# A change to a kernel

A Trainium2 kernel in raw Bass. Each change is traced through the code before it is run; then its result is given, and at the end why.

## The inputs

From the reference program:

~~~python
D_MODEL = 1024
BATCH = 1
SEQ = 256
DEPTH = 2
NORM_EPS = 1e-6
ROPE_THETA = 500000.0
A_HEADS = 4
A_HEAD_DIM = 64
A_WIDTH = A_HEADS * A_HEAD_DIM
A_DECAY_LORA = 64
A_ICLR_LORA = 64
A_GATE_LORA = 160
A_GN_EPS = 64e-5
A_SIZES = (A_WIDTH, A_WIDTH, A_WIDTH, A_DECAY_LORA, A_ICLR_LORA, A_GATE_LORA)
A_PROJ = sum(A_SIZES)
B_HEADS = 4
B_HEAD_DIM = 64
B_WIDTH = B_HEADS * B_HEAD_DIM
B_ROT_DIM = B_HEAD_DIM // 4
B_PATTERNS = ((128, 1), (512, 4), (2048, 16))
B_BLOCK = 128
B_PROJ = 3 * B_WIDTH
C_HEADS = 4
C_NOPE_DIM = 128
C_ROPE_DIM = 64
C_V_DIM = 128
C_Q_LORA = 256
C_KV_LORA = 128
C_WIDTH = C_HEADS * C_V_DIM
C_Q_BLOCK = 128
C_PROJ = C_Q_LORA + C_KV_LORA + C_ROPE_DIM
MIX_WIDTH = A_WIDTH + B_WIDTH + C_WIDTH
P_TOTAL = A_PROJ + B_PROJ + C_PROJ
D_FF = ((8 * D_MODEL + 767) // 768) * 256
HEAD_DIM = 64
MEM_HEADS = 4
MEM_WIDTH = MEM_HEADS * HEAD_DIM
SB_HEADS = (D_MODEL - MEM_WIDTH) // (2 * HEAD_DIM)
MOBA_HEADS = SB_HEADS
SB_WIDTH = SB_HEADS * HEAD_DIM
def setup_inputs(seed=0):
    out = dict(first_inputs(seed))
    for name, value in second_inputs(seed + 1).items():
        if name != "x":
            out[name + "_2"] = value
    return out
def setup_inputs(seed=0):
    import zlib
    import numpy as np
    out = dict(_drawn_inputs(seed))
    spreads = {}
    factors = {'attn_norm_g': 2.669,
     'a_decay_up': 5.286,
     'a_k_k': 7.391,
     'a_k_a': 5.259,
     'a_ln_w': 6.452,
     'a_ln_b': 5.55,
     'c_q_norm_g': 8.0,
     'c_kv_norm_g': 8.0,
     'final_norm_g': 2.668,
     'norm_g_2': 5.115,
     'mem_norm_g_2': 8.0,
     'final_norm_g_2': 2.797}
    for name, (base, spread) in spreads.items():
        noise = np.random.default_rng([zlib.crc32(name.encode()), seed]).standard_normal(out[name].shape)
        drawn = base * np.exp(spread * noise) if base else spread * noise
        out[name] = __import__('jax').numpy.asarray(drawn.astype(out[name].dtype))
    for name, factor in factors.items():
        out[name] = (out[name] * factor).astype(out[name].dtype)
    return out
~~~

## The kernel

This version passes the check below. Parts that the changes do not touch are left out, as marked.

~~~python
import math
from contextlib import ExitStack
import numpy as np
import concourse.bass as bass
from concourse import mybir
fp32 = mybir.dt.float32
f32r = mybir.dt.float32r
i32 = mybir.dt.int32
ALU = mybir.AluOpType
ACT = mybir.ActivationFunctionType
AX = mybir.AxisListType
T, D, DEPTH, P = 256, 1024, 2, 128
NT = T // P
KT = D // P
EPS = 1e-6
THETA = 500000.0
CHUNK = 2048
HD = 64
AW = 256
# ... lines 20 to 30 left out
C_OUT = 4
S_SBQ, S_SBK, S_MBQ, S_MBK, S_MEQ, S_GATE = 0, 3, 6, 9, 12, 14
N_PT2 = 22
C_MEM = 2
C_IN2 = 14
Q_G, Q_MU, Q_W0, Q_A0, Q_KK, Q_KA, Q_RK, Q_LW, Q_LB, Q_CQ, Q_CKV, Q_GF = 0, 8, 17, 19, 21, 23, 25, 27, 29, 31, 33, 34
N_PRM = 42
# ... lines 38 to 40 left out
    at = 0
# ... lines 42 to 50 left out
def constants():
    c = {array: np.zeros((P, w), np.float32) for array, w in WIDTH.items()}
    def put(name, a):
        array, at, w = CONSTS[name]
# ... lines 55 to 75 left out
    put("lev", np.concatenate(lev, 1))
    def rotation(dim, rot):
        r = np.zeros((P, P))
# ... lines 79 to 90 left out
    d0, d1 = np.zeros((P, P)), np.zeros((P, P))
    d0[:64, :64] = eye[:64, :64]
    d1[:64, 64:] = eye[:64, :64]
    put("dup", np.concatenate([d0, d1], 1))
    put("causal", np.concatenate([np.zeros((P, P)), np.where(col <= row, 0.0, NEG)], 1))
# ... lines 96 to 100 left out
    put("dil", np.concatenate([dilated(row, col), dilated(row + P, keys)], 1))
    past0, past1 = keys > row, (col > row)
    past = np.concatenate([past0, past1], 1)
# ... lines 104 to 106 left out
    inv = np.float32(THETA) ** (-np.arange(8, dtype=np.float32) * np.float32(2.0) / np.float32(16))
    ch = p % HD
    fr = np.where(ch < 16, inv[ch % 8], 0).astype(np.float32)
    ang = (fr[:, None] * np.arange(T, dtype=np.float32)[None, :]).astype(np.float32).astype(np.float64)
    put("cos2", np.cos(ang))
    put("sin2", np.sin(ang))
    fb = (1.0 / (THETA ** (np.arange(0, 16, 2) / 16))).astype(np.float32)
    fc = (1.0 / (THETA ** (np.arange(0, 64, 2) / 64))).astype(np.float32)
    put("freq", np.stack([np.where(ch < 16, fb[ch % 8], 0), fc[ch % 32]], 1))
    return c
class Chain:
    def __init__(self, eng, sem, own):
        self.eng, self.sem, self.own, self.count = eng, sem, own, {}
# ... lines 120 to 125 left out
        self.eng.wait_ge(self.sem(name), self.count[name])
    def __call__(self, ins, name=None):
# ... lines 128 to 160 stand in the diff
    return dram[(bass.ds(layer, 1), *index)].rearrange("a p n -> p (a n)")
class Kernel:
    def __init__(self, nc, ctx, io):
        self.nc, self.ctx, self.io = nc, ctx, io
        self.sems = {}
        self.X = self.sb("x_res", [P, NT, D])
# ... lines 167 to 172 stand in the diff
        self.cst_sb = {"both": self.sb("consts_both", [P, WIDTH["both"]])}
        self.banks = [ctx.enter_context(nc.psum_tensor(f"bank{i}", [P, 512], fp32)) for i in range(8)]
    def sb(self, name, shape, dt=fp32, c=None):
        return (c or self.ctx).enter_context(self.nc.sbuf_tensor(name, shape, dt))
    def sem(self, name):
        if name not in self.sems:
            self.sems[name] = self.ctx.enter_context(self.nc.semaphore(name))
        return self.sems[name]
    def cst(self, name):
        array, at, w = CONSTS[name]
        return self.cst_sb[array][:, at:at + w]
    def clear(self):
        with self.nc.Block() as block:
            @block.sync
            def _(sp):
                numbers = [s.num for s in self.sems.values()]
                sp.sem_clear(range(min(numbers), max(numbers) + 1))
    def norm_transpose(self, pe, tag, src):
        for k in range(KT):
            for t in range(NT):
                at = (k % 2) * T + t * P
                last = self.nc.tensor.transpose(self.banks[k // 2][:, at:at + P],
                                                src[:, t, k * P:(k + 1) * P], self.cst("ident"))
            if k % 2:
                last.then_inc(self.sem(tag + "transposed"), 1)
    def norm_hi(self, act, tag, g, HI):
        for k in range(KT):
            if k % 2 == 0:
                act.wait_ge(self.sem(tag + "transposed"), k // 2 + 1)
            self.nc.scalar.activation(HI[:, k, :], self.banks[k // 2][:, (k % 2) * T:(k % 2 + 1) * T],
                                      ACT.Identity, bias=self.cst("zero"),
                                      scale=g[:, k:k + 1]).then_inc(self.sem(tag + "h_hi"), 1)
    def norm_lo(self, dve, tag, g, HI, LO):
        for k in range(KT):
            if k % 2 == 0:
                dve.wait_ge(self.sem(tag + "h_hi"), k + 2)
            self.nc.vector.scalar_tensor_tensor(
                LO[:, k, :], self.banks[k // 2][:, (k % 2) * T:(k % 2 + 1) * T], g[:, k:k + 1],
                HI[:, k, :].bitcast(fp32), ALU.mult, ALU.subtract).then_inc(self.sem(tag + "h_lo"), 1)
    def rms(self, act, tag, src, scratch, n=0):
        for t in range(NT):
            self.nc.scalar.activation(scratch, src[:, t, :], ACT.Square, bias=self.cst("zero"),
                                      accum_out=self.SS[:, n + t:n + t + 1]).then_inc(self.sem(tag + "squares"), 1)
# ... lines 216 to 235 left out
    def mm_channel(self, pe, st, i, bank, HI, LO, tag=None):
        TE = self.nc.tensor
        hi, lo = (x.rearrange("p (k j c) -> p k j c", k=KT, j=2) for x in st.slot(i))
        for j in range(2):
            o = bank[:, j * T:(j + 1) * T]
            for k in range(KT):
                if tag is not None and j == 0:
                    pe.wait_ge(self.sem(tag + "h_lo"), k + 1)
                TE.matmul(o, hi[:, k, j, :], HI[:, k, :], start=(k == 0), stop=False)
                TE.matmul(o, hi[:, k, j, :], LO[:, k, :], start=False, stop=False)
                last = TE.matmul(o, lo[:, k, j, :], HI[:, k, :], start=False, stop=(k == KT - 1))
        last.then_inc(st.chunk_used, 1)
    def mm_token(self, pe, st, i, outs, ks, HI, LO, first, final, tag=None):
        TE = self.nc.tensor
        hi, lo = st.slot(i)
# ... lines 251 to 253 left out
        if tag is not None:
            steps.sort(key=lambda step: step[2])
        for t, n, x in steps:
            o, k, tt = outs[t][n], ks[x], slice(t * P, (t + 1) * P)
            if tag is not None:
                pe.wait_ge(self.sem(tag + "h_lo"), k + 1)
            at = slice(x * cols + n * w, x * cols + (n + 1) * w)
            TE.matmul(o, HI[:, k, tt], hi[:, at], start=(first and x == 0), stop=False)
            TE.matmul(o, HI[:, k, tt], lo[:, at], start=False, stop=False)
            last = TE.matmul(o, LO[:, k, tt], hi[:, at], start=False, stop=(final and x == len(ks) - 1))
        last.then_inc(st.chunk_used, 1)
class Attention:
    def __init__(self, K, c, tag, groups):
        self.K, self.groups = K, groups
        self.PR = K.sb("probs_" + tag, [P, NT, 4, T], c=c)
        self.PRT = K.sb("probsT_" + tag, [P, 4, 2 * T], c=c)
        self.NM = K.sb("neg_max_" + tag, [P, NT, 4], c=c)
        self.SU = K.sb("exp_sum_" + tag, [P, NT, 4], c=c)
# ... lines 272 to 280 left out
    def softmax_max(self, dve, ch, g, kt, scale, bias):
        V, nh = self.K.nc.vector, self.groups[g]
        for t in range(NT):
            n, i = kt[t], nh // 2
            dve.wait_ge(self.K.sem("scores"), NT * g + t + 1)
            for b in range(2):
                src = self.K.banks[(6 if t == 0 else 4) + b][:, 0:i * n].rearrange("p (i n) -> p i n", i=i)
                dst = self.PR[:, t, b:nh:2, 0:n]
                if bias is None:
                    ch.post(V.tensor_scalar(dst, src, scale, None, ALU.mult))
                else:
                    row = bias[t].rearrange("p (i n) -> p i n", i=1).to_broadcast([P, i, n])
                    ch.post(V.scalar_tensor_tensor(dst, src, scale, row, ALU.mult, ALU.add))
            ch.sync()
            V.tensor_reduce(self.NM[:, t, 0:nh], self.PR[:, t, 0:nh, 0:n], AX.X, ALU.max,
# ... lines 296 to 313 left out
    def transpose(self, pe, g, kt):
        full = kt[0] == T
        for x in range(self.groups[g]):
            if x == 0:
                pe.wait_ge(self.K.sem("probs"), NT * (g + 1))
            for s in range(NT):
                for t in range(NT):
                    if s * P < kt[t]:
                        at = s * T + (t * P if s == 0 or full else 0)
                        last = self.K.nc.tensor.transpose(
                            self.K.banks[4 + x][:, at:at + P], self.PR[:, t, x, s * P:(s + 1) * P],
                            self.K.cst("ident"))
            last.then_inc(self.K.sem("probs_T"), 1)
    def copy_T(self, act, g, kt):
        w = kt[0] + kt[1]
        for x in range(self.groups[g]):
            act.wait_ge(self.K.sem("probs_T"), self.before(g) + x + 1)
            self.K.nc.scalar.activation(self.PRT[:, x, 0:w], self.K.banks[4 + x][:, 0:w],
                                        ACT.Copy).then_inc(self.K.sem("probs_T_sb"), 1)
# ... lines 333 to 341 left out
def block_setup(K):
    nc, io, sem, RT = K.nc, K.io, K.sem, K.RT
    V = nc.vector
# ... lines 345 to 350 stand in the diff
            def _(sp):
                sp.dma_start(K.cst_sb["both"][:, :], io["consts_both"]).then_inc(sem("consts_in"), 16)
# ... lines 353 to 359 stand in the diff
                dve.wait_ge(sem("freq_in"), 16)
# ... lines 361 to 363 left out
                c2 = float(np.float32(int((2 * math.pi - c1) * 2 ** 21) / 2 ** 21))
                c3 = 2 * math.pi - c1 - c2
                magic = 1.5 * 2.0 ** 23
                pi = float(np.nextafter(np.float32(math.pi), np.float32(0)))
                for f in range(2):
# ... lines 369 to 375 left out
                    ch(V.tensor_scalar(r[:, :], ang[:, :], math.pi / 2, None, ALU.add))
# ... lines 377 to 384 stand in the diff
                act.wait_ge(sem("tables"), 1)
        K.clear()
def block_mix1(K, layer):
    nc, io, sem, cst, banks = K.nc, K.io, K.sem, K.cst, K.banks
    V, S, TE, G = nc.vector, nc.scalar, nc.tensor, nc.gpsimd
# ... lines 390 to 398 stand in the diff
        WUKV = SML[:, 2304:3328]
        PJ = K.sb("proj", [P, N_PT, T], c=c)
        DV = K.sb("dil_v", [P, NT, 256], c=c)
        at = Attention(K, c, "1", [4, 4])
# ... lines 403 to 438 left out
        prm = lambda q, i=0: PRM[:, q + i:q + i + 1]
        unit = lambda t, h: 4 * t + h
        def rope(src, rot, f, dst, ch, name):
            ch.post(V.tensor_tensor(R1[:, :, :], src, RT[:, 2 * f:2 * f + 1, :].to_broadcast([P, 2, T]), ALU.mult))
            ch(V.tensor_tensor(R2[:, :, :], two(rot), RT[:, 2 * f + 1:2 * f + 2, :].to_broadcast([P, 2, T]), ALU.mult))
            ch(V.tensor_tensor(dst, R1[:, :, :], R2[:, :, :], ALU.add), name)
        def token_mix(dve, ch, q):
            tiles = [t for t in (2 * q, 2 * q + 1) if t <= T_MISC]
            n, a = len(tiles), tiles[0]
            ch.post(V.tensor_tensor(DS[:, 0:n, 1:T], PJ[:, a:a + n, 0:T - 1], PJ[:, a:a + n, 1:T], ALU.subtract))
            ch(V.tensor_scalar(DS[:, 0:n, 0:1], PJ[:, a:a + n, 0:1], -1.0, None, ALU.mult))
            for x, t in enumerate(tiles):
                ch.post(V.scalar_tensor_tensor(PJ[:, t, :], DS[:, x, :], prm(Q_MU, t), PJ[:, t, :],
# ... lines 452 to 775 left out
        def attention_pe(pe):
# ... lines 777 to 816 left out
            for n, src in enumerate((CQR, CKR)):
                pe.wait_ge(sem("lat_sb"), 3 + n)
                TE.matmul(banks[4 + n][:, :], cst("rotc"), src, start=True, stop=True).then_inc(sem("lat_turned"), 1)
# ... lines 820 to 838 left out
        def attention_dve(dve, ch):
# ... lines 840 to 854 left out
            for j, q in enumerate((Q_CKV, Q_CQ, Q_CQ + 1)):
                ch.post(V.scalar_tensor_tensor(CN[:, j, :], PJ[:, T_CKV + j, :], prm(q), R1[:, min(j, 1), :],
# ... lines 857 to 859 left out
            for n, src in enumerate((CQR, CKR)):
                dve.wait_ge(sem("lat_turned"), n + 1)
                rope(src, banks[4 + n][:, :], 1, src, ch, "lat_roped")
# ... lines 863 to 869 left out
            for i in range(2):
                dve.wait_ge(sem("yc_hi"), i + 1)
                ch(V.tensor_tensor(LO[:, 4 + 2 * i:6 + 2 * i, :], two(banks[4 + i][:, :]),
                                   HI[:, 4 + 2 * i:6 + 2 * i, :].bitcast(fp32), ALU.subtract), "yc_lo")
        def attention_act(act):
# ... lines 875 to 881 left out
            S.activation(HI[:, 2:4, :], two(banks[4][:, :]), ACT.Copy).then_inc(sem("yb_hi"), 1)
# ... lines 883 to 890 left out
            for n, (dst, bank) in enumerate(outs):
                act.wait_ge(sem("lat_out"), n + 1)
                src = banks[bank][:, :] if n >= 6 else two(banks[bank][:, :])
                S.activation(dst, src, ACT.Copy).then_inc(sem("lat_sb"), 1)
# ... lines 895 to 902 left out
            for i in range(2):
                S.activation(HI[:, 4 + 2 * i:6 + 2 * i, :], two(banks[4 + i][:, :]), ACT.Copy).then_inc(sem("yc_hi"), 1)
# ... lines 905 to 917 stand in the diff
                for q in range(C_IN1):
# ... lines 919 to 924 left out
                    if q < C_IN1 - 1:
                        K.mm_channel(pe, st, q, bank, HI, LO, None if q else "")
                    else:
                        K.mm_token(pe, st, q, [[bank[:, 0:256]], [bank[:, 256:512]]], range(KT), HI, LO, True, True)
# ... lines 929 to 936 left out
                for q in range(C_OUT):
                    n, half_k = q // 2, q % 2
                    st.arrived(pe, C_IN1 + q)
                    K.mm_token(pe, st, C_IN1 + q, [[banks[2 * n + t][:, :]] for t in range(NT)],
                               range(4 * half_k, 4 * half_k + 4), HI, LO, half_k == 0, half_k == 1)
# ... lines 942 to 950 stand in the diff
                    if q == C_IN1 - 1:
                        act.wait_ge(st.chunk_used, q + 1)
                        for t in range(NT):
                            S.activation(DV[:, t, :], banks[4 + q % 4][:, t * T:(t + 1) * T], ACT.Copy,
                                         scale=K.RS[:, t:t + 1]).then_inc(sem("v_projected"), 1)
                    st.split_hi(act, q + 2)
# ... lines 957 to 960 left out
                    pass
# ... lines 962 to 973 stand in the diff
                K.rms_row(dve, "", banks[0], K.RSB[:, :])
                for q in range(C_IN1):
                    if q < C_IN1 - 1:
                        dve.wait_ge(st.chunk_used, q + 1)
# ... lines 978 to 981 left out
                    st.split_lo(dve, q + 2)
# ... lines 983 to 987 left out
                for q in range(C_IN1 + 2, N):
# ... lines 989 to 994 stand in the diff
            @block.gpsimd
# ... lines 996 to 999 left out
def block_ffn(K, layer):
    nc, io, sem, cst, banks = K.nc, K.io, K.sem, K.cst, K.banks
# ... lines 1002 to 1009 stand in the diff
        SIL = K.sb("silu", [P, NT, 512], c=c)
# ... lines 1011 to 1013 left out
        for w in FBLOCKS:
            for _ in range(2):
                m = KT * w // CHUNK
                units.append((n, m, w))
# ... lines 1018 to 1023 stand in the diff
        def transposes(pe, b):
            pe.wait_ge(sem("up_used"), NT * (b + 1))
            w = FBLOCKS[b]
            for q in range(w // T):
                if b:
                    pe.wait_ge(sem("gated_lo"), 2 * (b - 1) + q + 1)
                for j in range(2):
                    for t in range(NT):
                        last = TE.transpose(banks[6 + q][:, j * T + t * P:j * T + (t + 1) * P],
# ... lines 1033 to 1041 stand in the diff
                load(sp)
            @block.tensor
            def _(pe):
                K.norm_transpose(pe, "", K.X)
                for s, (a, m, w) in enumerate(units):
                    b, up = s // 2, s % 2
                    if s >= 3:
                        pe.wait_ge(sem("up_used" if (s - 3) % 2 else "gate_used"), NT * ((s - 3) // 2 + 1))
                    outs = [[bk[:, 0:w]] for bk in pair(s)]
                    for q in range(m):
                        st.arrived(pe, a + q)
                        K.mm_token(pe, st, a + q, outs, range(q * KT // m, (q + 1) * KT // m), HI, LO, q == 0, q == m - 1,
# ... lines 1054 to 1066 left out
            def hi_T(act, b):
                for q in range(FBLOCKS[b] // T):
                    n = 2 * b + q
                    act.wait_ge(sem("gated_T"), n + 1)
                    S.activation(GHI[:, 4 * b + 2 * q:4 * b + 2 * q + 2, :], two(banks[6 + q][:, :]),
                                 ACT.Copy).then_inc(sem("gated_hi"), 1)
            def lo_T(dve, b):
                for q in range(FBLOCKS[b] // T):
                    dve.wait_ge(sem("gated_hi"), 2 * b + q + 1)
                    k = slice(4 * b + 2 * q, 4 * b + 2 * q + 2)
                    V.tensor_tensor(GLO[:, k, :], two(banks[6 + q][:, :]), GHI[:, k, :].bitcast(fp32),
# ... lines 1078 to 1086 stand in the diff
                    b, up = s // 2, s % 2
                    for q in range(m):
                        if q == m - 1:
                            act.wait_ge(st.chunk_used, a + m)
# ... lines 1091 to 1097 left out
                        if a + q + 3 < N:
                            st.split_hi(act, a + q + 3)
                    if not up and b:
                        hi_T(act, b - 1)
# ... lines 1102 to 1113 stand in the diff
                    b, up = s // 2, s % 2
                    for q in range(m):
                        if q == m - 1:
                            if up:
                                dve.wait_ge(sem("gate_used"), NT * (b + 1))
                                dve.wait_ge(st.chunk_used, a + m)
# ... lines 1120 to 1124 left out
                        if a + q + 3 < N:
                            st.split_lo(dve, a + q + 3)
                    if not up and b:
                        lo_T(dve, b - 1)
# ... lines 1129 to 1134 stand in the diff
                        xs = K.X[:, t, n * 512:(n + 1) * 512]
                        ch(V.tensor_tensor(xs, xs, banks[2 * t + n][:, :], ALU.add))
        K.clear()
def block_final(K, gain, out=None):
    nc, sem, X = K.nc, K.sem, K.X
    with ExitStack() as c:
        GB = K.sb("final_g_" + gain, [P, D], c=c)
        XS = K.sb("final_squares_" + gain, [P, D], c=c)
        with nc.Block() as block:
            @block.sync
            def _(sp):
                sp.dma_start(GB[:, :], K.io[gain]).then_inc(sem("gain_in"), 16)
                if out is not None:
                    sp.wait_ge(sem("final"), NT)
                    sp.dma_start(out.rearrange("b (t p) d -> p (b t) d", p=P), X[:, :, :]).then_inc(sem("stored"), 16)
                    sp.wait_ge(sem("stored"), 16)
            @block.scalar
            def _(act):
                K.rms(act, "", X, XS[:, :])
            @block.vector
            def _(dve):
                K.rms_inverse(dve, "")
                dve.wait_ge(sem("gain_in"), 16)
                for t in range(NT):
                    nc.vector.scalar_tensor_tensor(X[:, t, :], X[:, t, :], K.RS[:, t:t + 1], GB[:, :], ALU.mult,
                                                   ALU.mult).then_inc(sem("final"), 1)
        K.clear()
def block_mix2(K, layer):
    nc, io, sem, cst, banks = K.nc, K.io, K.sem, K.cst, K.banks
    V, S, TE, G = nc.vector, nc.scalar, nc.tensor, nc.gpsimd
    HI, LO = K.HI, K.LO
    N = C_MEM + C_IN2 + C_OUT
    MEM0, OUT0 = C_IN2, C_IN2 + C_MEM
# ... lines 1168 to 1175 stand in the diff
        MRS = K.sb("mem_rs_row", [P, T], c=c)
        spread = lambda row: row[:, :].rearrange("p (j t) -> p j t", j=1).to_broadcast([P, 2, T])
        MHI = K.sb("mem_hi", [P, KT, T], f32r, c)
        MLO = K.sb("mem_lo", [P, KT, T], f32r, c)
        MK = K.sb("mem_k", [P, 2, T], c=c)
        MV = K.sb("mem_v", [P, NT, 256], c=c)
        PJ = K.sb("proj2", [P, N_PT2, T], c=c)
        PV = K.sb("proj2_v", [P, 3, NT, 256], c=c)
        at = Attention(K, c, "2", [4, 2, 4])
# ... lines 1185 to 1193 left out
        rows = lambda x: slice(64 * (x % 2), 64 * (x % 2) + 64)
# ... lines 1195 to 1220 left out
        def stick_act(act):
            ch = Chain(act, sem, "act_step")
            sc = HD ** -0.5
            for h in range(6):
                act.wait_ge(sem("sb_s"), h + 1)
                ch.post(S.activation(ZS[:, h, :], banks[h % 4][:, 0:384], ACT.Copy, scale=sc), "sb_z")
# ... lines 1227 to 1248 left out
        def out_dve(dve, ch, bank, tile, n):
            w = slice(tile, tile + n)
            src = bank[:, 0:n * T].rearrange("p (j t) -> p j t", j=n)
            ch(V.tensor_tensor(MX[:, 0:n, :], src, GT[:, w, :], ALU.mult))
            ch(V.tensor_copy(HI[:, w, :], MX[:, 0:n, :]))
            ch(V.tensor_tensor(LO[:, w, :], MX[:, 0:n, :], HI[:, w, :].bitcast(fp32), ALU.subtract), "mixed_out")
# ... lines 1255 to 1279 left out
        def soft_dve(dve, ch):
            for i in range(3):
                dve.wait_ge(sem("turned"), i + 1)
                src = PJ[:, S_MBQ + 2 * i:S_MBQ + 2 * i + 2, :]
                tab = lambda n: cst(n).rearrange("p (j t) -> p j t", j=1).to_broadcast([P, 2, T])
                ch.post(V.tensor_tensor(R1[:, :, :], src, tab("cos2"), ALU.mult))
                ch(V.tensor_tensor(R2[:, :, :], two(banks[4 + i][:, :]), tab("sin2"), ALU.mult))
                ch(V.tensor_tensor(src, R1[:, :, :], R2[:, :, :], ALU.add), "roped")
# ... lines 1288 to 1298 left out
            return q < NCH or q == MEM0
# ... lines 1300 to 1312 stand in the diff
                for q in range(OUT0):
# ... lines 1314 to 1320 left out
                    if q == 6:
                        pe.wait_ge(sem("mem_in"), 16)
                        pe.wait_ge(sem("rs_row"), 1)
                        K.norm_transpose(pe, "mem_", MEM)
                    if q == 10:
                        pe.wait_ge(sem("mem_h_lo"), KT)
                        K.rms_spread(pe, "mem_", DG, banks[0])
                    bank = banks[4 + q % 4]
                    h, l = (MHI, MLO) if q >= MEM0 else (HI, LO)
                    if channel_major(q):
                        K.mm_channel(pe, st, q, bank, h, l, None if q else "")
                    else:
                        K.mm_token(pe, st, q, [[bank[:, 0:256]], [bank[:, 256:512]]], range(KT), h, l, True, True)
# ... lines 1334 to 1337 left out
                for q in range(C_OUT):
                    n, half_k = q // 2, q % 2
                    st.arrived(pe, OUT0 + q)
                    K.mm_token(pe, st, OUT0 + q, [[banks[2 * n + t][:, :]] for t in range(NT)],
# ... lines 1342 to 1350 stand in the diff
                    if q == 3:
                        act.wait_ge(sem("mem_in"), 16)
                        K.rms(act, "mem_", MEM, XN[:, :], NT)
                    if q == 6:
                        K.norm_hi(act, "mem_", PRM[:, KT:2 * KT], MHI)
                    if not channel_major(q):
                        act.wait_ge(st.chunk_used, q + 1)
                        act.wait_ge(sem("mem_rs"), 1)
                        for t in range(NT):
                            n = t if q < MEM0 else NT + t
                            dst = PV[:, q - NCH, t, :] if q < MEM0 else MV[:, t, :]
                            S.activation(dst, banks[4 + q % 4][:, t * T:(t + 1) * T], ACT.Copy,
                                         scale=K.RS[:, n:n + 1]).then_inc(sem("v_projected"), 1)
                    st.split_hi(act, q + 2)
# ... lines 1365 to 1367 left out
                stick_act(act)
# ... lines 1369 to 1380 stand in the diff
                K.rms_row(dve, "", banks[0], K.RSB[:, :])
                for q in range(OUT0):
                    if channel_major(q):
                        dve.wait_ge(st.chunk_used, q + 1)
# ... lines 1385 to 1387 left out
                    st.split_lo(dve, q + 2)
# ... lines 1389 to 1391 left out
                    if q == 6:
                        K.norm_lo(dve, "mem_", PRM[:, KT:2 * KT], MHI, MLO)
# ... lines 1394 to 1399 left out
                for q in range(OUT0 + 2, N):
# ... lines 1401 to 1406 stand in the diff
            @block.gpsimd
# ... lines 1408 to 1411 left out
def program(nc, io, out, stop=None):
    with ExitStack() as ctx:
        K = Kernel(nc, ctx, io)
        block_setup(K)
        with nc.Fori(0, DEPTH) as layer:
            block_mix1(K, layer)
            if stop != "mix1":
                block_ffn(K, layer)
        if stop in ("mix1", "stack1"):
            return block_final(K, "gain1", out)
        block_final(K, "gain1")
        with nc.Fori(0, DEPTH) as layer:
            block_mix2(K, layer)
# ... lines 1425 to 1428 left out
def flat_chunks(parts):
    return np.ascontiguousarray(np.stack([p.reshape(DEPTH, P, CHUNK) for p in parts], 1), dtype=np.float32)
# ... lines 1431 to 1433 left out
def columns(v):
    return v.reshape(DEPTH, -1, P).transpose(0, 2, 1)
def layout(a):
# ... lines 1437 to 1439 left out
    w = np.concatenate([w, np.zeros((DEPTH, D, 1), np.float32)], 2)
    pad = w.shape[2] - 1
    A, B, C = 0, 1056, 1824
    cols = np.concatenate([
# ... lines 1444 to 1448 left out
    io = {"w_mix1": flat_chunks(parts)}
    gate, up = (tiles_k(a[n], r(FF)) for n in ("ffn_w_gate", "ffn_w_up"))
    down = tiles_k(a["ffn_w_down"], r(D))
    parts, at = [], 0
    for wd in FBLOCKS:
        m = KT * wd // CHUNK
        for x in (gate, up):
            parts += [x[:, :, q * KT // m:(q + 1) * KT // m, at:at + wd] for q in range(m)]
        at += wd
    parts += [down[:, :, 2 * q:2 * q + 2, :] for q in range(FK // 2)]
    io["w_ffn"] = flat_chunks(parts)
    mu = np.zeros((DEPTH, 9 * P), np.float32)
    m = a["a_mu"]
    mu[:, 0:1024] = m[:, np.concatenate([768 + r(128), 896 + r(128), 256 + r(256), r(256), 512 + r(256)])]
    mu[:, 1024 + 64:1024 + 96] = m[:, 1024:1056]
    prm = [a["attn_norm_g"], mu, a["a_w0"], a["a_a0"], a["a_k_k"], a["a_k_a"], a["a_r_k"].reshape(DEPTH, AW),
           a["a_ln_w"], a["a_ln_b"], a["c_q_norm_g"], a["c_kv_norm_g"], a["ffn_norm_g"]]
    io["prm"] = np.ascontiguousarray(np.concatenate([columns(p) for p in prm], 2))
    small = np.zeros((DEPTH, P, N_SMALL), np.float32)
# ... lines 1468 to 1472 left out
    uq = np.concatenate([(head * 192 + r(128)[None]).ravel(), (head * 192 + 128 + r(64)[None]).ravel()])
    small[:, :, 768:2304] = tiles_k(a["c_w_uq"], uq).reshape(DEPTH, P, 1536)
    ukv = np.concatenate([(head * 256 + r(128)[None]).ravel(), (head * 256 + 128 + r(128)[None]).ravel()])
# ... lines 1476 to 1479 left out
    cols = np.concatenate([0 * s + r(s), 1 * s + r(s), 4 * s + r(s), 5 * s + r(s), 8 * s + r(256),
                           3 * s + r(s), 7 * s + r(s), 8 * s + 256 + r(256), 2 * s + r(s), 6 * s + r(s)])
# ... lines 1482 to 1488 stand in the diff
    for n, v in (("gain1", "final_norm_g"), ("gain2", "final_norm_g_2")):
        io[n] = np.ascontiguousarray(np.broadcast_to(a[v], (P, D)))
# ... lines 1491 to 1493 left out
def kernel(**inputs):
# ... lines 1495 to 1498 left out
    io = {n: nc.dram_tensor(f"in_{n}", a.shape, mybir.dt.from_np(a.dtype), kind="ExternalInput").ap()
# ... lines 1500 to 1504 left out
~~~

## The check

Each version is built for the chip and then run in the instruction-level simulator with its race detector on. The run must end, and the outputs must be finite and agree with the reference within bounds. A version can fail by a data race, a semaphore race, a deadlock, NaN or inf, wrong values, a read of memory that it has not written, or a refusal by the build. The simulator fills memory that was never written with NaN and refuses most reads of bytes that still belong to an earlier tile. The race detector takes semaphore waits and drains, with what follows from them, as order. Queue order serves between TensorE's matmuls and transposes, except in the row-tile case below; on another engine it does not order a compute instruction's write after an earlier compute instruction's read, whatever the distance. It also counts as data races, when nothing orders them, two engines on one PSUM bank and 32-partition quadrant, reads included; two matmuls from different row tiles of one tiling mode into one bank and quadrant; and two Pool instructions in which different Q7 cores both read or both write the same 16 partitions, the cores being counted from each operand's start partition. A wait on an engine's compute instruction covers its earlier compute instructions. Most reads of SBUF or PSUM bytes last written under another tensor's name are refused, padding included.

## Change 1, to the kernel above

~~~diff
--- before.py
+++ after.py
@@ -128,33 +128,57 @@
         self.post(ins, name)
         self.sync(name)
 class Stream:
-    def __init__(self, nc, ctx, sem, tag, raw, split):
-        self.nc, self.RAW, self.SPL = nc, raw, split
-        self.raw = ctx.enter_context(nc.sbuf_tensor(f"w_raw_{tag}", [P, raw, CHUNK], fp32))
-        self.hi = ctx.enter_context(nc.sbuf_tensor(f"w_hi_{tag}", [P, split, CHUNK], f32r))
-        self.lo = ctx.enter_context(nc.sbuf_tensor(f"w_lo_{tag}", [P, split, CHUNK], f32r))
-        self.chunk_in = [sem(f"chunk_in{i}") for i in range(raw)]
-        self.hi_ready, self.lo_ready, self.chunk_used = sem("hi_ready"), sem("lo_ready"), sem("chunk_used")
+    def __init__(self, K, raw, split):
+        self.nc, self.raw, self.split = K.nc, raw, split
+        self.RAW, self.SPL = len(raw), len(split)
+        self.chunk_in = [K.sem(f"chunk_in{i}") for i in range(self.RAW)]
+        self.hi_ready, self.lo_ready, self.chunk_used = K.sem("hi_ready"), K.sem("lo_ready"), K.sem("chunk_used")
     def load(self, sp, i, src):
-        if i >= self.RAW:
-            sp.wait_ge(self.hi_ready, i - self.RAW + 1)
-            sp.wait_ge(self.lo_ready, i - self.RAW + 1)
-        sp.dma_start(self.raw[:, i % self.RAW, :], src).then_inc(self.chunk_in[i % self.RAW], 16)
+        if i >= self.RAW and i > self.RAW:
+            sp.wait_ge(self.hi_ready, i - self.RAW)
+            sp.wait_ge(self.lo_ready, i - self.RAW)
+        sp.dma_start(self.raw[i % self.RAW], src).then_inc(self.chunk_in[i % self.RAW], 16)
     def split_hi(self, act, i):
-        act.wait_ge(self.chunk_in[i % self.RAW], 16 * (i // self.RAW + 1))
+        loads = i // self.RAW + (i % self.RAW >= 2)
+        if loads:
+            act.wait_ge(self.chunk_in[i % self.RAW], 16 * loads)
         if i >= self.SPL:
             act.wait_ge(self.chunk_used, i - self.SPL + 1)
-        self.nc.scalar.activation(self.hi[:, i % self.SPL, :], self.raw[:, i % self.RAW, :],
-                                  ACT.Copy).then_inc(self.hi_ready, 1)
+        self.hi_part(self.raw[i % self.RAW], self.split[i % self.SPL]).then_inc(self.hi_ready, 1)
     def split_lo(self, dve, i):
-        dve.wait_ge(self.hi_ready, i + 1)
-        self.nc.vector.tensor_tensor(self.lo[:, i % self.SPL, :], self.raw[:, i % self.RAW, :],
-                                     self.hi[:, i % self.SPL, :].bitcast(fp32),
-                                     ALU.subtract).then_inc(self.lo_ready, 1)
+        dve.wait_ge(self.hi_ready, i)
+        self.lo_part(self.raw[i % self.RAW], self.split[i % self.SPL]).then_inc(self.lo_ready, 1)
+    def hi_part(self, raw, split):
+        return self.nc.scalar.activation(split[0], raw, ACT.Copy)
+    def lo_part(self, raw, split):
+        return self.nc.vector.tensor_tensor(split[1], raw, split[0].bitcast(fp32), ALU.subtract)
     def arrived(self, pe, i):
-        pe.wait_ge(self.lo_ready, i + 1)
+        if i:
+            pe.wait_ge(self.lo_ready, i)
     def slot(self, i):
-        return self.hi[:, i % self.SPL, :], self.lo[:, i % self.SPL, :]
+        return self.split[i % self.SPL]
+class Ahead:
+    def __init__(self, K, st, n, raw, split):
+        self.K, self.st, self.n, self.raw, self.split = K, st, n, raw, split
+    def load(self, sp, src):
+        st = self.st
+        for x in range(2):
+            last = max([i for i in range(self.n) if st.raw[i % st.RAW] is self.raw[x]], default=0)
+            if last:
+                sp.wait_ge(st.hi_ready, last)
+                sp.wait_ge(st.lo_ready, last)
+            sp.dma_start(self.raw[x], src[x]).then_inc(self.K.sem("ahead_in"), 16)
+            sp.wait_ge(self.K.sem("ahead_in"), 16 * (x + 1))
+    def split_hi(self, act):
+        st = self.st
+        act.wait_ge(self.K.sem("ahead_in"), 16)
+        last = max([i for i in range(self.n) if st.split[i % st.SPL] is self.split], default=None)
+        if last is not None:
+            act.wait_ge(st.chunk_used, last + 1)
+        st.hi_part(self.raw[0], self.split).then_inc(self.K.sem("ahead_hi"), 1)
+    def split_lo(self, dve):
+        dve.wait_ge(self.K.sem("ahead_hi"), 1)
+        self.st.lo_part(self.raw[0], self.split)
 def two(ap):
     return ap.rearrange("p (j t) -> p j t", j=2)
 def row_of(dram, layer, *index):
@@ -167,6 +191,11 @@
         self.RT = self.sb("rope_tables", [P, 4, T])
         self.HI = self.sb("act_hi", [P, KT, T], f32r)
         self.LO = self.sb("act_lo", [P, KT, T], f32r)
+        self.PRM = self.sb("prm", [P, N_PRM])
+        raw = self.sb("w_raw", [P, 2, CHUNK])
+        hi, lo = self.sb("w_hi", [P, 2, CHUNK], f32r), self.sb("w_lo", [P, 2, CHUNK], f32r)
+        self.raw = [raw[:, i, :] for i in range(2)]
+        self.split = [(hi[:, i, :], lo[:, i, :]) for i in range(2)]
         self.SS = self.sb("norm_ss", [P, 2 * NT])
         self.RS = self.sb("norm_rs", [P, 2 * NT])
         self.RSB = self.sb("norm_rs_row", [P, T])
@@ -345,6 +374,7 @@
     with ExitStack() as c:
         K.cst_sb["first"] = K.sb("freq_consts", [P, WIDTH["first"]], c=c)
         POSI = K.sb("pos_i", [P, T], i32, c)
+        ahead = Ahead(K, Stream(K, K.raw, K.split), 0, K.raw, K.split[0])
         pos, ang, turns, r = (K.sb(f"rope_{n}", [P, T], c=c) for n in ("pos", "ang", "turns", "r"))
         with nc.Block() as block:
             @block.sync
@@ -353,7 +383,10 @@
                 sp.dma_start(K.cst_sb["first"][:, :], io["consts_first"]).then_inc(sem("freq_in"), 16)
                 sp.dma_start(POSI[:, :], io["positions"]).then_inc(sem("pos_in"), 16)
                 sp.dma_start(K.X[:, :, :], io["x"].rearrange("b (t p) d -> p (b t) d", p=P)).then_inc(sem("x_in"), 16)
+                sp.dma_start(K.PRM[:, :], io["prm"][0]).then_inc(sem("prm_in"), 16)
+                ahead.load(sp, [io["w_mix1"][0, i] for i in range(2)])
                 sp.wait_ge(sem("x_in"), 16)
+                sp.wait_ge(sem("prm_in"), 16)
             @block.vector
             def _(dve):
                 ch = Chain(dve, sem, "dve_step")
@@ -377,8 +410,10 @@
                     ch(V.tensor_scalar(turns[:, :], r[:, :], pi, -2 * math.pi, ALU.is_gt, ALU.mult))
                     ch(V.tensor_tensor(r[:, :], r[:, :], turns[:, :], ALU.add))
                     ch(V.tensor_scalar(RT[:, 2 * f, :], r[:, :], pi, -pi, ALU.min, ALU.max), "angles")
+                ahead.split_lo(dve)
             @block.scalar
             def _(act):
+                ahead.split_hi(act)
                 act.wait_ge(sem("angles"), 2)
                 act.wait_ge(sem("consts_in"), 16)
                 nc.scalar.activation(RT[:, :, :], RT[:, :, :], ACT.Sin, bias=K.cst("zero")).then_inc(sem("tables"), 1)
@@ -390,9 +425,10 @@
     HI, LO, RT = K.HI, K.LO, K.RT
     with ExitStack() as c:
         K.cst_sb["first"] = K.sb("consts_first", [P, WIDTH["first"]], c=c)
-        st = Stream(nc, c, sem, "mix1", 2, 2)
+        st = Stream(K, K.raw, K.split)
         N = C_IN1 + C_OUT
-        PRM = K.sb("prm", [P, N_PRM], c=c)
+        ahead = Ahead(K, st, N, K.raw[::-1], K.split[1])
+        PRM = K.PRM
         SML = K.sb("small_w", [P, N_SMALL], c=c)
         UP = SML[:, 0:768].rearrange("p (a c) -> p a c", a=3)
         WUQ = SML[:, 768:2304].rearrange("p (k c) -> p k c", k=2)
@@ -905,13 +941,12 @@
         with nc.Block() as block:
             @block.sync
             def _(sp):
-                sp.dma_start(PRM[:, :], row_of(io["prm"], layer, slice(None), slice(None))).then_inc(sem("prm_in"), 16)
-                st.load(sp, 0, row_of(io["w_mix1"], layer, 0, slice(None), slice(None)))
-                st.load(sp, 1, row_of(io["w_mix1"], layer, 1, slice(None), slice(None)))
+                st.load(sp, 2, row_of(io["w_mix1"], layer, 2, slice(None), slice(None)))
                 sp.dma_start(K.cst_sb["first"][:, :], io["consts_first"]).then_inc(sem("consts_in"), 16)
                 sp.dma_start(SML[:, :], row_of(io["small"], layer, slice(None), slice(None))).then_inc(sem("small_in"), 16)
-                for i in range(2, N):
+                for i in range(3, N):
                     st.load(sp, i, row_of(io["w_mix1"], layer, i, slice(None), slice(None)))
+                ahead.load(sp, [row_of(io["w_ffn"], layer, i, slice(None), slice(None)) for i in range(2)])
             @block.tensor
             def _(pe):
                 K.norm_transpose(pe, "", K.X)
@@ -942,9 +977,7 @@
             @block.scalar
             def _(act):
                 ch = Chain(act, sem, "act_step")
-                act.wait_ge(sem("prm_in"), 16)
                 K.norm_hi(act, "", PRM[:, Q_G:Q_G + KT], HI)
-                st.split_hi(act, 0)
                 K.rms(act, "", K.X, XN[:, D:2 * D])
                 st.split_hi(act, 1)
                 for q in range(C_IN1):
@@ -962,12 +995,11 @@
                 rwkv_act_end(act, ch)
                 for q in range(C_IN1 + 2, N):
                     st.split_hi(act, q)
+                ahead.split_hi(act)
             @block.vector
             def _(dve):
                 ch = Chain(dve, sem, "dve_step")
-                dve.wait_ge(sem("prm_in"), 16)
                 K.norm_lo(dve, "", PRM[:, Q_G:Q_G + KT], HI, LO)
-                st.split_lo(dve, 0)
                 K.rms_inverse(dve, "")
                 K.rms_diagonal(dve, "", XN)
                 st.split_lo(dve, 1)
@@ -989,6 +1021,8 @@
                     st.split_lo(dve, q)
                 for n in range(2):
                     dve.wait_ge(st.chunk_used, C_IN1 + 2 * n + 2)
+                    if n:
+                        ahead.split_lo(dve)
                     for t in range(NT):
                         xs = K.X[:, t, n * 512:(n + 1) * 512]
                         ch(V.tensor_tensor(xs, xs, banks[2 * n + t][:, :], ALU.add))
@@ -1002,8 +1036,11 @@
     V, S, TE = nc.vector, nc.scalar, nc.tensor
     HI, LO = K.HI, K.LO
     with ExitStack() as c:
-        st = Stream(nc, c, sem, "ffn", 4, 3)
-        GF = K.sb("ffn_g", [P, KT], c=c)
+        raw = K.sb("w_raw_ffn", [P, 2, CHUNK], c=c)
+        split = K.sb("w_hi_ffn", [P, CHUNK], f32r, c), K.sb("w_lo_ffn", [P, CHUNK], f32r, c)
+        st = Stream(K, [K.raw[1], K.raw[0], raw[:, 0, :], raw[:, 1, :]],
+                    [K.split[1], K.split[0], (split[0][:, :], split[1][:, :])])
+        GF = K.PRM[:, Q_GF:Q_GF + KT]
         XN = K.sb("ffn_squares", [P, D], c=c)
         GHI = K.sb("gated_hi", [P, FK, T], f32r, c)
         GLO = K.sb("gated_lo", [P, FK, T], f32r, c)
@@ -1018,6 +1055,7 @@
                 n += m
         first_down = n
         N = n + FK // 2
+        ahead = Ahead(K, st, N, K.raw, K.split[0])
         NB = len(FBLOCKS)
         pair = lambda s: (banks[2 * (s % 3)], banks[2 * (s % 3) + 1])
         last_chunk = [a + m - 1 for a, m, _ in units]
@@ -1033,9 +1071,12 @@
                                             GU[:, t, (2 * q + j) * P:(2 * q + j + 1) * P], cst("ident"))
                 last.then_inc(sem("gated_T"), 1)
         def load(sp):
-            sp.dma_start(GF[:, :], row_of(io["prm"], layer, slice(None), slice(Q_GF, Q_GF + KT))).then_inc(sem("g_in"), 16)
-            for i in range(N):
+            for i in range(2, N):
                 st.load(sp, i, row_of(io["w_ffn"], layer, i, slice(None), slice(None)))
+            sp.wait_ge(sem("h_lo"), KT)
+            sp.dma_start(K.PRM[:, :], row_of(io["prm_after_ffn"], layer, slice(None), slice(None))).then_inc(sem("prm_in"), 16)
+            ahead.load(sp, [row_of(io["w_after_ffn"], layer, i, slice(None), slice(None)) for i in range(2)])
+            sp.wait_ge(sem("prm_in"), 16)
         with nc.Block() as block:
             @block.sync
             def _(sp):
@@ -1078,9 +1119,8 @@
                                     ALU.subtract).then_inc(sem("gated_lo"), 1)
             @block.scalar
             def _(act):
-                act.wait_ge(sem("g_in"), 16)
                 K.norm_hi(act, "", GF, HI)
-                for i in range(3):
+                for i in range(1, 3):
                     st.split_hi(act, i)
                 K.rms(act, "", K.X, XN[:, :])
                 for s, (a, m, w) in enumerate(units):
@@ -1102,12 +1142,12 @@
                 hi_T(act, NB - 1)
                 for i in range(first_down + 3, N):
                     st.split_hi(act, i)
+                ahead.split_hi(act)
             @block.vector
             def _(dve):
                 ch = Chain(dve, sem, "dve_step")
-                dve.wait_ge(sem("g_in"), 16)
                 K.norm_lo(dve, "", GF, HI, LO)
-                for i in range(3):
+                for i in range(1, 3):
                     st.split_lo(dve, i)
                 K.rms_inverse(dve, "")
                 for s, (a, m, w) in enumerate(units):
@@ -1129,6 +1169,7 @@
                 lo_T(dve, NB - 1)
                 for i in range(first_down + 3, N):
                     st.split_lo(dve, i)
+                ahead.split_lo(dve)
                 dve.wait_ge(st.chunk_used, N)
                 for t in range(NT):
                     for n in range(2):
@@ -1168,8 +1209,9 @@
     NCH = N_PT2 // 2
     with ExitStack() as c:
         K.cst_sb["second"] = K.sb("consts_second", [P, WIDTH["second"]], c=c)
-        st = Stream(nc, c, sem, "mix2", 2, 2)
-        PRM = K.sb("prm2", [P, 2 * KT], c=c)
+        st = Stream(K, K.raw, K.split)
+        ahead = Ahead(K, st, N, K.raw, K.split[0])
+        PRM = K.PRM
         MEM = K.sb("mem", [P, NT, D], c=c)
         XN = K.sb("mix2_squares", [P, D], c=c)
         DG = K.sb("rs_diagonal", [P, T], c=c)
@@ -1300,13 +1342,15 @@
         with nc.Block() as block:
             @block.sync
             def _(sp):
-                sp.dma_start(PRM[:, :], row_of(io["prm2"], layer, slice(None), slice(None))).then_inc(sem("prm_in"), 16)
-                st.load(sp, 0, row_of(io["w_mix2"], layer, 0, slice(None), slice(None)))
-                st.load(sp, 1, row_of(io["w_mix2"], layer, 1, slice(None), slice(None)))
+                st.load(sp, 2, row_of(io["w_mix2"], layer, 2, slice(None), slice(None)))
                 sp.dma_start(K.cst_sb["second"][:, :], io["consts_second"]).then_inc(sem("consts_in"), 16)
                 sp.dma_start(MEM[:, :, :], io["mem"]).then_inc(sem("mem_in"), 16)
-                for i in range(2, N):
+                for i in range(3, N):
                     st.load(sp, i, row_of(io["w_mix2"], layer, i, slice(None), slice(None)))
+                sp.wait_ge(sem("mem_h_lo"), KT)
+                sp.dma_start(PRM[:, :], row_of(io["prm_after_mix2"], layer, slice(None), slice(None))).then_inc(sem("prm_in"), 16)
+                ahead.load(sp, [row_of(io["w_after_mix2"], layer, i, slice(None), slice(None)) for i in range(2)])
+                sp.wait_ge(sem("prm_in"), 16)
             @block.tensor
             def _(pe):
                 K.norm_transpose(pe, "", K.X)
@@ -1342,9 +1386,7 @@
                                range(4 * half_k, 4 * half_k + 4), HI, LO, half_k == 0, half_k == 1)
             @block.scalar
             def _(act):
-                act.wait_ge(sem("prm_in"), 16)
                 K.norm_hi(act, "", PRM[:, 0:KT], HI)
-                st.split_hi(act, 0)
                 K.rms(act, "", K.X, XN[:, :])
                 st.split_hi(act, 1)
                 for q in range(OUT0):
@@ -1369,12 +1411,11 @@
                 soft_act(act)
                 for q in range(OUT0 + 2, N):
                     st.split_hi(act, q)
+                ahead.split_hi(act)
             @block.vector
             def _(dve):
                 ch = Chain(dve, sem, "dve_step")
-                dve.wait_ge(sem("prm_in"), 16)
                 K.norm_lo(dve, "", PRM[:, 0:KT], HI, LO)
-                st.split_lo(dve, 0)
                 K.rms_inverse(dve, "")
                 K.rms_diagonal(dve, "", DG)
                 st.split_lo(dve, 1)
@@ -1401,6 +1442,8 @@
                     st.split_lo(dve, q)
                 for n in range(2):
                     dve.wait_ge(st.chunk_used, OUT0 + 2 * n + 2)
+                    if n:
+                        ahead.split_lo(dve)
                     for t in range(NT):
                         xs = K.X[:, t, n * 512:(n + 1) * 512]
                         ch(V.tensor_tensor(xs, xs, banks[2 * n + t][:, :], ALU.add))
@@ -1482,7 +1525,12 @@
     t = tiles_k(a["w_in_2"], cols)
     parts = [t[..., 256 * q:256 * (q + 1)] for q in range(C_IN2)] + [mk, mv] + out_chunks(a["w_out_2"])
     io["w_mix2"] = flat_chunks(parts)
-    io["prm2"] = np.ascontiguousarray(np.concatenate([columns(a["norm_g_2"]), columns(a["mem_norm_g_2"])], 2))
+    prm2 = np.zeros((DEPTH, P, N_PRM), np.float32)
+    prm2[:, :, 0:2 * KT] = np.concatenate([columns(a["norm_g_2"]), columns(a["mem_norm_g_2"])], 2)
+    nxt = np.minimum(r(DEPTH) + 1, DEPTH - 1)
+    io["w_after_mix2"], io["prm_after_mix2"] = io["w_mix2"][nxt, 0:2], prm2[nxt]
+    io["w_after_ffn"] = np.concatenate([io["w_mix1"][1:, 0:2], io["w_mix2"][0:1, 0:2]])
+    io["prm_after_ffn"] = np.concatenate([io["prm"][1:], prm2[0:1]])
     io["mem"] = np.ascontiguousarray(a["mem_2"].reshape(NT, P, D).transpose(1, 0, 2))
     io["x"] = a["x"]
     io["positions"] = np.ascontiguousarray(np.broadcast_to(a["positions"].astype(np.int32), (P, T)))
~~~

### Trace

1. The hunks in order.
 - `Stream` takes shared raw and split lists. Chunks 0 and 1 count as already loaded and chunk 0 as already split. `hi_ready`, `lo_ready` and `chunk_in*` counts shift, and `arrived(0)` no longer waits.
 - `Ahead` is new: semaphores `ahead_in`, `ahead_hi`, with two loads and one split for the following block.
 - `Kernel` gains persistent `prm`, `w_raw`, `w_hi`, `w_lo`.
 - Setup loads `prm` and mix1 chunks 0 and 1, and splits chunk 0 into `K.split[0]`.
 - Mix1 uses the shared stream, loads from chunk 2, and ends with an ahead load into `K.raw[::-1]`, `K.split[1]`.
 - Ffn uses raw order `[K.raw[1], K.raw[0], ..]` and takes `GF` from `K.PRM`. Its split loops become `range(1, 3)`; reload of `prm` and an ahead step follow.
 - Mix2 is changed likewise.
 - Layout adds `w_after_*` and `prm_after_*`.

2. Stream counts, RAW = 2. Chunk 1 makes `hi_ready` 1, so chunk i makes it i. `load(2)` writes raw slot 0 with no wait, because chunk 0 was split in the preceding block. `load(3)` waits for 1, which is chunk 1. `split_hi(2)` has `loads = 1`, so 16 on `chunk_in0`. `split_hi(3)` also has `loads = 1`, on `chunk_in1`. With RAW = 4, chunk 2 gives 0 + 1 = 1, chunk 4 gives 1 on slot 0, and chunk 6 gives 1 + 1 = 2 on slot 2. These agree with the DMAs issued. `split_hi(3)` with SPL = 2 waits `chunk_used >= 2`, which is chunk 1 consumed. The counts close.

3. `Ahead` in setup: n = 0, so `last` is 0 for the loads and None for the split. The first DMA must reach 16 before the second is issued by `sp.wait_ge(self.K.sem("ahead_in"), 16 * (x + 1))`. ACT's wait for 16 therefore cannot be met by parts of both DMAs. The Trainium skill's DMA page warns of exactly that for two in-flight DMAs on one semaphore; the wait closes it. DVE waits `ahead_hi`, which carries the DMA order with it.

4. Ahead in mix1. Whatever N is, `last` finds the final chunk in each raw slot and waits `hi_ready` and `lo_ready` of that index, which step 2 showed is that chunk's count. `split_hi` waits `chunk_used >= last + 1` for `K.split[1]`. Ffn chunk 0 then expects `K.raw[1]`, `K.split[1]`, and chunk 1 `K.raw[0]`. These are the slots filled, and the `is` tests compare the same objects, since reversing a list keeps them. DVE's split follows `chunk_used` of the last chunk at n = 1 and the `ahead_hi` wait. This closes.

5. Ahead in ffn. D_FF = 11 × 256 = 2816, giving 22 gate and up chunks and 11 down chunks, so N = 33 if the blocks cover D_FF. `K.raw[0]` is slot 1, last 29; `K.raw[1]` is slot 0, last 32. `K.split[0]` is split slot 1, last 31, so ACT waits `chunk_used >= 32`. PE reaches that without the ahead step, since chunk 31 needs only ordinary splits. No cycle appears.

6. Does the reload of `prm` overrun its readers in ffn? The DMA follows `sp.wait_ge(sem("h_lo"), KT)`. The eighth `h_lo` comes after every `norm_lo`, and DVE waited `h_hi` up to 8, so ACT's reads are covered too. Mix2 waits `mem_h_lo` at KT, after both norms. The contents follow the layers: after ffn, layer 0 gives `io["prm"][1]` and layer 1 gives `prm2[0]`; `prm2` is padded to N_PRM, so the shapes match.

7. The removed waits: what did `arrived(0)` order besides the weights? Formerly PE waited `lo_ready >= 1`. DVE raised that with `st.split_lo(0)`, which stands after `K.norm_lo(...)` in its queue. That wait covered all eight `norm_lo` reads of the transposed banks, and through `h_hi` all eight `norm_hi` reads. Now `if i:` skips it. Each block needs a check of which PSUM banks its first chunk writes.

8. Mix1 and mix2. `norm_transpose` fills `banks[k // 2]`, that is banks 0 to 3. The mix2 line `bank = banks[4 + q % 4]` gives bank 4 for q = 0, and the printed reads in mix1 use `banks[4 + q % 4]` as well; mix1's own assignment is left out. Bank 4 does not meet the norm readers, and `mm_channel` waits `h_lo` before each k. No conflict is shown there.

9. Ffn. `pair = lambda s: (banks[2 * (s % 3)], banks[2 * (s % 3) + 1])`, so unit 0 writes banks 0 and 1. `outs = [[bk[:, 0:w]] for bk in pair(s)]`. At s = 0 the `if s >= 3` wait is skipped, and `st.arrived(pe, 0)` now does nothing. The call's last argument is left out, so both readings are tried.
 - With a tag, the steps are sorted by x and the first matmul waits only `h_lo >= 1`. It then writes `banks[0][:, 0:w]` for t = 0, and the next group writes bank 1.
 - Without a tag, PE has no wait at all before it writes those banks.

10. Who still reads bank 0 at `h_lo = 1`? `norm_lo` at k = 1 reads `self.banks[0][:, T:2T]`, and k = 2 and 3 read bank 1. `norm_hi` at k = 2 and 3 reads bank 1 on ACT. `h_lo = 1` shows only that k = 0 was finished. DVE's k = 1 instruction and PE's first matmul become eligible together, with nothing between them.

11. Could the k-ordered `h_lo` waits still protect them? The wait before the k = 1 matmuls comes after the k = 0 matmuls have already written both banks with `start=True`. The waits are counted for the LO and HI data; before the first writes they are too low for the release of the banks. ACT's `act.wait_ge(sem(tag + "transposed"), ...)` concerns the transposes, not the matmuls. Queue order on PE puts the transposes before the matmuls, but says nothing about DVE or ACT readers.

12. Does disjointness save it? With w = 512 the write covers columns 256 to 511 that k = 1 reads; with w = 256 it is still the same bank. All 128 partitions are involved. The Trainium skill's PSUM page says two engines on one bank and quadrant collide even at different addresses, reads included. The check counts that as a data race too. The suspicion stands.

13. Remaining places, briefly. `GF` is an AP slice used as `g[:, k:k + 1]`, as `PRM[:, ...]` already was. Storage moves from per-block tensors to shared ones of like size; the ffn stream is still 4 raw and 3 split, and `prm` adds 168 bytes less the removed `ffn_g`. Any further waits on `prm_in` would stand in left-out lines.

14. Ranking: the ffn bank race is met in the first ffn block, after a mix1 block in which no fault was shown. It does not depend on timing for an order-based detector, since no wait links the k = 1 reads to the first matmul. Wrong values could follow, since lost activations would feed HI and LO, but the unordered access comes first. The forecast is a data race on PSUM banks 0 and 1 in `block_ffn`.

Verdict before the run: it fails with a data race (chance of passing: 4 in 100).

### Result

The version failed with a data race.

~~~text
PsumBankConflict: PSUM bank conflict (core 0): PE WRITE(bank0) and the earlier DVE READ(bank0) both use PSUM bank 0, partitions 0-31, and nothing orders them: the earlier instruction is DVE instruction #210 and engine PE is only synchronized with DVE instructions through #209.
Prior Instruction I-3328 : DVE TensorScalarPtr out=[dt.float32r@act_lo_set+256:[[2048, 128], [1, 256]]] in=[dt.float32@bank0_set+256:[[512, 128], [1, 256]], dt.float32@prm_set+35:[[42, 128], [1, 1]], dt.float32@act_hi_set+256:[[2048, 128], [1, 256]]] op0=AluOpType.mult reverse0=False op1=AluOpType.subtract reverse1=False apply_transpose=False is_tensor_scalar_addr=False is_scalar_tensor_tensor=True is_tensor_tensor_scan=False negate_second_output=False  update:S[h_lo]++1
Current Instruction I-2183 :  PE Matmult wait:S[h_lo]>=1 out=[dt.float32@bank0_set:[[512, 128], [1, 512]]] in=[dt.float32r@w_hi_set+2048:[[4096, 128], [1, 512]], dt.float32r@act_hi_set:[[2048, 128], [1, 128]]] start_tensor_calc=True stop_tensor_calc=False tile_size=(128, 128) tile_position=(0, 0) 
~~~

## Trying a fix

Steps 9 and 10 found this: PE's Matmult I-2183, which waits only for `h_lo` at 1, writes bank 0 while `norm_lo` at k = 1, DVE #210 (I-3328), is unordered. `block_ffn` needs the wait for all norm reads that `arrived(pe, 0)` used to supply.

~~~diff
--- before.py
+++ after.py
@@ -1085,4 +1085,5 @@
             def _(pe):
                 K.norm_transpose(pe, "", K.X)
+                pe.wait_ge(sem("h_lo"), KT)
                 for s, (a, m, w) in enumerate(units):
                     b, up = s // 2, s % 2
~~~

At `h_lo` of 8, every `norm_lo` read is complete. DVE's last `h_hi` wait is for 8, so every `norm_hi` read is covered too. Neither engine needs a PE matmul to get there, so no cycle appears. The mix blocks write their first chunks elsewhere. The remaining risk is a second fault later in ffn, in mix2 or in left-out lines; the recounted stream, `prm` and ahead orders show none. Chance of passing: 88 in 100.

The patched version passed the check.

The run confirms that a PE wait for the norm readers clears the conflict, with no second fault; the patched version was not run on a chip. It cures the fault with more order than needed. The cause says "all norm reads", but unit 0 writes banks 0 and 1, whose last reader is k = 3, so `h_lo` at 4 suffices for them by the printed lines; that count was not run. Unit 1, on banks 2 and 3, comes after `st.arrived(pe, 1)`, whose `lo_ready` count is raised behind all of `norm_lo` in DVE's queue. The wait for 8 also orders unit 0's first matmuls after the norm reads of banks 2 and 3, which that unit does not write. "The mix blocks write their first chunks elsewhere" is printed for mix2 and rests on left-out lines for mix1.

## Why change 1 failed

One PSUM bank and quadrant may not be used by two engines without order, reads included: the check states it, and so does the Trainium skill's PSUM page. Before the change, `lo_ready >= 1` came from `split_lo(0)`, queued on DVE after all of `norm_lo`, and so protected the reads. On a chip, accesses that overlap in time could give `PSUM_COLLISION` with mostly wrong reads, and `start=True` could overwrite activations not yet read.

The trace in hindsight. Steps 7, 9 and 10 decided it, and they hold. Step 9 left open whether a tag was passed and step 12 whether w is 512, both resting on left-out lines; the message settles them for unit 0 with `wait:S[h_lo]>=1` and a 512-column output. Mix1's own bank assignment in step 8 stays unprinted; the patched version leaves the mix blocks as the change made them and passes. The counts in step 5 (22 + 11 = 33 chunks, last chunks 29, 32 and 31 in their slots) hold, given blocks that cover D_FF. The trace named no second fault, and the run showed none.

To carry over. When a change drops a wait on an instruction, check which earlier accesses in that engine's queue the wait also covered, with what that engine had itself waited for, and whether the instructions behind the dropped wait touch the same memory, which for PSUM means the same bank and quadrant.
